# A change to a kernel

A Trainium2 kernel in Tile. Each change is traced through the code before it is run; then its result is given, and at the end why.

## The inputs

From the reference program:

~~~python
D_MODEL = 1024
BATCH = 1
SEQ = 1024
DEPTH = 1
HEAD_DIM = 64
NA_HEADS = 8
NA_WIDTH = NA_HEADS * HEAD_DIM
NA_KH = 8
NA_KW = 16
GRID_W = 64
SWA_Q_HEADS = 8
SWA_KV_HEADS = 2
SWA_WIDTH = SWA_Q_HEADS * HEAD_DIM
SWA_KV_WIDTH = SWA_KV_HEADS * HEAD_DIM
SWA_WINDOW = 128
SWA_BLOCK = 128
ROPE_THETA = 10000.0
MIX_WIDTH = NA_WIDTH + SWA_WIDTH
LN_EPS = 1e-5
MASK_VALUE = -1e30
SECTION_WIDTHS = (NA_WIDTH, NA_WIDTH, NA_WIDTH, NA_WIDTH, SWA_WIDTH, SWA_KV_WIDTH, SWA_KV_WIDTH, SWA_WIDTH)
IN_WIDTH = sum(SECTION_WIDTHS)
SPLIT_POINTS = tuple(sum(SECTION_WIDTHS[:i + 1]) for i in range(len(SECTION_WIDTHS) - 1))
DEEPNORM_ALPHA = (2.0 * DEPTH) ** 0.25
DEEPNORM_BETA = (8.0 * DEPTH) ** -0.25
kernel_name = "hymba_natten_swa_deepnorm_encoder"
_drawn_inputs = setup_inputs
def setup_inputs(seed: int = 0) -> dict:
    key = jax.random.key(seed)
    k_x, k_in, k_rpb, k_sink, k_out, k_g, k_b = jax.random.split(key, 7)
    x = jax.random.normal(k_x, (BATCH, SEQ, D_MODEL), jnp.float32)
    col_scale = jnp.concatenate([
        jnp.ones((2 * NA_WIDTH,), jnp.float32),
        jnp.full((NA_WIDTH,), DEEPNORM_BETA, jnp.float32),
        jnp.ones((NA_WIDTH + SWA_WIDTH + SWA_KV_WIDTH,), jnp.float32),
        jnp.full((SWA_KV_WIDTH,), DEEPNORM_BETA, jnp.float32),
        jnp.ones((SWA_WIDTH,), jnp.float32),
    ])
    w_in = jax.random.normal(k_in, (DEPTH, D_MODEL, IN_WIDTH), jnp.float32) * (D_MODEL ** -0.5) * col_scale
    rel_pos_bias = 0.02 * jax.random.normal(k_rpb, (DEPTH, NA_HEADS, 2 * NA_KH - 1, 2 * NA_KW - 1), jnp.float32)
    sink_logits = 0.5 * jax.random.normal(k_sink, (DEPTH, SWA_Q_HEADS), jnp.float32)
    w_out = jax.random.normal(k_out, (DEPTH, MIX_WIDTH, D_MODEL), jnp.float32) * (MIX_WIDTH ** -0.5) * DEEPNORM_BETA
    ln_gain = 1.0 + 0.02 * jax.random.normal(k_g, (DEPTH, D_MODEL), jnp.float32)
    ln_bias = 0.02 * jax.random.normal(k_b, (DEPTH, D_MODEL), jnp.float32)
    return {"x": x, "w_in": w_in, "rel_pos_bias": rel_pos_bias, "sink_logits": sink_logits,
            "w_out": w_out, "ln_gain": ln_gain, "ln_bias": ln_bias}
def setup_inputs(seed=0):
    import zlib
    import numpy as np
    out = dict(_drawn_inputs(seed))
    spreads = {}
    factors = {'rel_pos_bias': 64.0, 'sink_logits': 64.0, 'ln_gain': 7.316, 'ln_bias': 7.415}
    for name, (base, spread) in spreads.items():
        noise = np.random.default_rng([zlib.crc32(name.encode()), seed]).standard_normal(out[name].shape)
        drawn = base * np.exp(spread * noise) if base else spread * noise
        out[name] = __import__('jax').numpy.asarray(drawn.astype(out[name].dtype))
    for name, factor in factors.items():
        out[name] = (out[name] * factor).astype(out[name].dtype)
    return out
~~~

## The kernel

This version passes the check below. Parts that the changes do not touch are left out, as marked.

~~~python
from contextlib import ExitStack
import concourse.bass as bass
import concourse.tile as tile
from concourse import mybir
from concourse.masks import make_identity
F32 = mybir.dt.float32
F32R = mybir.dt.float32r
F16 = mybir.dt.float16
I32 = mybir.dt.int32
BF16 = mybir.dt.bfloat16
AF = mybir.ActivationFunctionType
ALU = mybir.AluOpType
S = 1024
D = 1024
HD = 64
GW = 64
ROWS = 16
KT = D // 128
ALPHA = 2.0 ** 0.25
EPS = 1e-5
NEG = -1e30
PSCALE = 2.0 ** 14
MSCALE = 2.0 ** -44
QSCALE = 2.0 ** -15
LTT, LPP, BP, BH, BR, ND, NA, NX, F1 = 1, 6, 2, 9, 5, 1, 1, 6, 0.2
NSPLIT, NP = 6, 2
ORDER = ["zb0", "zb1", "zb2", "kb", "qb0", "zb3", "qb1", "z0", "qb2", "k0", "qb3", "z1", "q0", "k1", "q1",
         "k2", "q2", "z2", "k3", "q3", "z3"]
NPRO = 6
NS = 21 - NPRO
NR = 8
FILL = ORDER[NPRO:]
FILL_AT = [0, 8, 17, 25, 33, 41, 49, 57, 66, 74, 81, 89, 97, 105, 112, 121, 123.5, 126, 128, 131, 136]
ZTAG = {"z3": "zv", "z1": "zc", "z2": "zs", "zb2": "zd", "z0": "ze"}
KO = (2, 3, 4, 5, 6, 7, 0, 1)
X1_AT = ((0,), (1,), (2,), (3, 4), (5,), (6, 7), (), ())
Z3_END = 119
WIN_AT = [186, 202, 218, 234]
VA_AT = [46, 49, 52, 55]
VA_STEP = [(0, 1, 1), (0, 1, 3), (1, 0, 1), (1, 0, 3)]
WO_TAG = ("wor", "wor", "raw", "raw") + ("wr",) * 5 + ("wor", "wor", "raw", "raw", "raw", "wr", "wr")
WO_SCAN = ((9, 2), (12, 4), (10, 6), (13, 8), (14, 10), (15, 13))
WO_PREV = {15: ("s", 9), 0: ("s", 10), 1: ("s", 15), 2: ("s", 12), 3: ("s", 13), 11: ("s", 14)}
WO_SCALE = 55
M_AT = [26, 42, 57, 80]
POP2_AT = (105, 112)
WO_AT = [67, 71, 75, 79, 84, 88, 93, 98]
WO_LD = [16, 22, 19, 25, 36, 39, 42, 45, 48, 112, 116, 28, 130, 130, 130, 130]
WP = 256
WIN0 = (0, 8, 24, 40)
WINW = (24, 32, 32, 24)
NROW = (11, 12)
NKEY = tuple(12 * w for w in WINW)
BOFF = (0, 23 * WINW[0], 23 * WINW[0], 23 * (WINW[0] + WINW[1]))
BTOT = 23 * (WINW[0] + WINW[1] + WINW[3])
ROPE_PERM = list(range(0, 16)) + list(range(32, 48)) + list(range(16, 32)) + list(range(48, 64))
SWAP = list(range(16, 32)) + list(range(0, 16))
def hybrid_block(ctx, tc, xT, x, wt, wv, wo, bias, sink, gain, lbias, cos, sin, bmask, out):
    nc = tc.nc
    PS = bass.MemoryType.PSUM
    const = ctx.enter_context(tc.tile_pool(name="const", bufs=1))
    big = ctx.enter_context(tc.tile_pool(name="big", bufs=8))
    wp = ctx.enter_context(tc.tile_pool(name="wp", bufs=3))
    zp = ctx.enter_context(tc.tile_pool(name="zp", bufs=1))
    dram = ctx.enter_context(tc.tile_pool(name="dram", bufs=1, space=bass.MemoryType.DRAM))
    ps2 = ctx.enter_context(tc.tile_pool(name="ps2", bufs=2, space=PS))
    ps1 = ctx.enter_context(tc.tile_pool(name="ps1", bufs=1, space=PS))
    def bank(tag):
        bufs = {"pj": 2, "s": 4, "t": 2}[tag]
        return (ps1 if bufs == 1 else ps2).tile([128, 512], F32, tag=tag, name=f"ps_{tag}", bufs=bufs)
    vd = dram.tile([4, S, 256], F16, name="vd")
    vwin = [dram.tile([4, ROWS, WINW[b] * 256], F16, name=f"vwin{b}") for b in range(4)]
    taken = [0]
    def big_tile(name, shape=(128, 2, 512), dt=F32R):
        n = taken[0]
        taken[0] += 1
        tag = "big" if n < 8 or 16 <= n < 24 or n >= 32 + NS else "big2"
        return big.tile(list(shape), dt, tag=tag, name=name)
    xh, xl, x16h, x16l = {}, {}, {}, {}
    for half in range(2):
        for k in range(KT):
            t = big_tile(f"x{half}{k}", dt=F32 if half else F32R)
            xh[half, k], xl[half, k] = t[:, 0, :], t[:, 1, :]
    zt = {}
    def zslot(name, tag="z"):
        return zp.tile([128, S], F32, tag=tag, name=name, bufs=3 if tag == "z" else 1)
    identf = const.tile([128, 128], F32, name="identf")
    make_identity(nc, identf)
    vb = zp.tile([128, 8, 2, 2, HD], F16, tag="zv", name="vb", bufs=1)
    vsc = const.tile([128, 1], F32, name="vsc")
    vrs = const.tile([128, 1], F32, name="vrs")
    zc = const.tile([128, 3], F32, name="zc")
    zi = const.tile([128, 2], F32, name="zi")
    mc = const.tile([128, 1], F32, name="mc")
    wom = const.tile([128, 16], F32, name="wom")
    wog = const.tile([128, 1], F32, name="wog")
    wos = const.tile([128, 1], F32, name="wos")
    yc = const.tile([128, 1], F32, name="yc")
    invt = const.tile([128, 2], F32, name="invt")
    NT = len(ORDER)
    unit = const.tile([128, 2], F32, name="unit")
    runit = const.tile([128, 2], F32, name="runit")
    xrs, xsc, wvs = unit[:, 0:1], runit[:, 0:1], runit[:, 1:2]
    vdq = const.tile([128, 1], F32, name="vdq")
    NW = NPRO + 1
    wm = const.tile([128, 2 * NPRO + NS], F32, name="wm")
    wg = const.tile([128, NW], F32, name="wg")
    wsc = const.tile([128, NW], F32, name="wsc")
    inv = const.tile([128, NW], F32, name="inv")
    sg = const.tile([128, 3], F32, name="sg")
    rsg = const.tile([128, 1], F32, name="rsg")
    junk = zp.tile([128, 2048], BF16, tag="ze", name="junk", bufs=1)
    warm = const.tile([128, 128], F16, name="warm")
    nc.vector.memset(warm, 0.0)
    ones = const.tile([128, 128], BF16, name="ones")
    nc.vector.memset(ones, 2.0 ** -13)
    bm = const.tile([128, 384], F32, name="bm")
    sk = const.tile([128, 8], F32, name="sk")
    nsk = const.tile([128, 8], F32, name="nsk")
    raws, parts, tiles = {}, {}, {}
    def stk(kind):
        if kind == "q":
            return tiles["kq"].tile([128, S], F16, tag="qs", name="qs", bufs=4)
        return tiles["kq"].tile([128, S], F16, tag="ks", name="ks", bufs=8)
    ENG = ("act", "dve", "pool", "sp")
    queues = {e: [] for e in ENG}
    clock = {"step": None}
    class Op:
        def __init__(self, eng, fn, deps, prio):
            self.eng, self.fn, self.deps, self.step = eng, fn, [d for d in deps if d is not None], None
            self.prio, self.born, self.lag = prio, clock["step"], 2 if eng == "sp" else 0
        def emit(self):
            self.fn()
            self.step = -1 if clock["step"] is None else clock["step"]
    def enq(eng, fn, *deps, prio=1, after=0):
        op = Op(eng, fn, deps, prio)
        if clock["step"] is not None:
            queues[eng].append(op)
        elif after:
            events.setdefault(ran[0] + after, []).append(op.emit)
        else:
            op.emit()
        return op
    ran, events = [0], {}
    def pop(eng, n, top=1, same=False):
        q = queues[eng]
        ready = [op for op in q if op.prio <= top and all(
            d.step is not None and d.step + d.lag < clock["step"] + (same and op.prio == 0 and d.eng == "act") for d in op.deps)]
        for op in sorted(ready, key=lambda op: op.prio)[:n]:
            q.remove(op)
            op.emit()
    def need(*ops):
        for op in ops:
            if op.step is None:
                need(*op.deps)
                queues[op.eng].remove(op)
                op.emit()
    NH = 2 * len(ORDER)
    NL = NH - 2 * NR
    def w_load(m):
        if m < NL:
            raw = wp.tile([128, 4, 128], F32, tag="wr", name=f"wr{m}", bufs=5)
            nc.sync.dma_start(raw, wt[m // 2, m % 2])
            raws[m] = raw
    def w_split(m):
        if m >= NH:
            return
        def hi():
            h = wp.tile([128, 4, 128], F16, tag="wh", name=f"wh{m}", bufs=4)
            l = wp.tile([128, 4, 128], F16, tag="wl", name=f"wl{m}", bufs=4)
            parts[m] = (h, l)
            nc.scalar.activation(h, raws[m], AF.Copy, scale=scale)
        def lo():
            h, l = parts[m]
            raw = raws.pop(m)
            nc.gpsimd.tensor_scalar(raw, raw, scale, 1.0, op0=ALU.mult, op1=ALU.mult)
            nc.gpsimd.tensor_sub(l, raw, h)
        g = min(m // 2, NPRO)
        scale = wsc[:, g:g + 1]
# ... lines 180 to 185 left out
    def w_scan(m):
        nc.scalar.activation(junk[:, :512], raws[m].rearrange("p k c -> p (k c)"), AF.Abs, accum_out=wm[:, m:m + 1])
# ... lines 188 to 190 left out
        ps = bank("t")
# ... lines 192 to 213 left out
    def own(kind, p, j):
        if (kind, p, j) not in stks:
            stks[kind, p, j] = stk(kind)
        return stks[kind, p, j]
    def split_hl(h, l, src, scaled, eng):
        def hi():
            if scaled:
                nc.scalar.activation(h(), src, AF.Copy, scale=QSCALE)
            else:
                nc.scalar.copy(h(), src)
        def lo():
            if scaled:
                nc.vector.scalar_tensor_tensor(l(), src, QSCALE, h(), op0=ALU.mult, op1=ALU.subtract)
            else:
                (nc.gpsimd if eng == "pool" else nc.vector).tensor_sub(l(), src, h())
        return hi, lo
    def split_q(p, half, src, dep=None):
        sl = slice(512 * half, 512 * half + 512)
        ops = []
# ... lines 233 to 241 left out
        return ops
    def split_k(p, half, src, dep=None):
        sl = slice(512 * half, 512 * half + 512)
        ops = []
# ... lines 246 to 251 left out
            def dup_(w, j=j, a=a, o=o):
                t = own(w, p, j)
                nc.gpsimd.tensor_copy(t[o, sl], t[a, sl])
# ... lines 255 to 261 left out
    def rope(ps, half):
        live = clock["step"] is not None
        sl = slice(512 * half, 512 * half + 512)
        eng, mul = ("pool", nc.gpsimd) if live else ("dve", nc.vector)
        raw = tiles["ap"].tile([128, 512], F32, tag="va", name="rp_raw", bufs=6)
        sw = tiles["ap"].tile([128, 512], F32, tag="va", name="rp_sw", bufs=6)
        o1 = enq("act", lambda: nc.scalar.activation(raw, ps, AF.Copy, scale=QSCALE), prio=0)
        o2 = enq("dve", lambda: nc.vector.stream_shuffle(sw, raw, SWAP), o1, after=2)
        o3 = enq(eng, lambda: mul.tensor_mul(raw, raw, tiles["cos"][:, sl]), o2, after=3)
        o4 = enq(eng, lambda: mul.tensor_mul(sw, sw, tiles["sin"][:, sl]), o2, after=3)
        o5 = enq(eng, lambda: mul.tensor_add(raw, raw, sw), o3, o4, after=4)
        return raw, o1, o5
# ... lines 274 to 301 left out
    def z_col(e):
        i = 0 if e in (4, 5, 6) else 1 if e == 7 else 2
        return zc[:, i:i + 1]
    groups = []
    def new_group():
        if len(groups) >= 2:
            need(*groups[-2])
        return bank("pj")
# ... lines 310 to 364 left out
    def run_to(c):
        while ran[0] < c:
            pump(1)
            ran[0] += 1
            for fn in events.pop(ran[0], ()):
                fn()
    def pump(n):
        while n > 0 and fill:
            try:
                next(fill[0])
                n -= 1
            except StopIteration:
                fill.pop(0)
    ordered = ExitStack()
    with ExitStack() as vctx:
        vp = vctx.enter_context(tc.tile_pool(name="vp", bufs=2))
        vw = vctx.enter_context(tc.tile_pool(name="vw", bufs=1))
        wvh, wvl = [], []
        wvm = vw.tile([128, KT], F32, name="wvm")
        ps = bank("t")
        for _ in range(26):
            nc.tensor.matmul(ps[:, :128], warm, warm, start=True, stop=True)
        wraw, xraw, nst = {}, {}, [0]
        def wv_stage(k):
            nst[0] += 1
            return vp.tile([128, 640], F32, tag=("wvr", "vt")[(nst[0] - 1) // 3 % 2], name="wvraw", bufs=3)
        def load_x(half, k, cuts=(0, 512)):
            raw = xraw[k] = vp.tile([128, 512], F32, tag="xr", name="xraw", bufs=4)
            for a, b in zip(cuts, cuts[1:]):
                nc.sync.dma_start(raw[:, a:b], xT[half, k, :, a:b])
                yield
            for a, b in zip(cuts, cuts[1:]):
                (nc.scalar.copy if len(cuts) == 2 else nc.vector.tensor_copy)(xh[half, k][:, a:b], raw[:, a:b])
                yield
            for a, b in zip(cuts, cuts[1:]):
                nc.vector.tensor_sub(xl[half, k][:, a:b], raw[:, a:b], xh[half, k][:, a:b].bitcast(F32))
                yield
        def load_wv(k, cuts=(0, 640)):
            raw = wraw[k] = wv_stage(k)
            for a, b in zip(cuts, cuts[1:]):
                nc.sync.dma_start(raw[:, a:b], wv[k, :, a:b])
                yield
            h = vw.tile([128, 640], F32R, name=f"wvh{k}")
            l = vw.tile([128, 640], F32R, name=f"wvl{k}")
            wvh.append(h)
            wvl.append(l)
            for a, b in zip(cuts, cuts[1:]):
                nc.scalar.copy(h[:, a:b], raw[:, a:b])
                yield
            for a, b in zip(cuts, cuts[1:]):
                (nc.gpsimd if k >= 6 else nc.vector).tensor_sub(l[:, a:b], raw[:, a:b], h[:, a:b].bitcast(F32))
                yield
        def first_tiles():
            xr = vp.tile([128, 512], F32, tag="xr", name="xraw", bufs=4)
            wr = wv_stage(0)
            h = vw.tile([128, 640], F32R, name="wvh0")
            l = vw.tile([128, 640], F32R, name="wvl0")
            wvh.append(h)
            wvl.append(l)
            for a in (0, 256):
                if a == 0:
                    nc.sync.dma_start(wr[:, :320], wv[0, :, :320])
                nc.sync.dma_start(xr[:, a:a + 256], xT[0, 0, :, a:a + 256])
            nc.sync.dma_start(wr[:, 320:], wv[0, :, 320:])
            xa, xb = xh[0, 0], xl[0, 0]
            for a in range(2):
                xs, ws = slice(256 * a, 256 * a + 256), slice(320 * a, 320 * a + 320)
                nc.scalar.copy(h[:, ws], wr[:, ws])
                nc.vector.tensor_copy(xa[:, xs], xr[:, xs])
                nc.vector.tensor_sub(xb[:, xs], xr[:, xs], xa[:, xs].bitcast(F32))
                nc.vector.tensor_sub(l[:, ws], wr[:, ws], h[:, ws].bitcast(F32))
        def wv_sum(k):
            nc.scalar.activation(junk[:, :640], wvh[k].bitcast(F32), AF.Abs, accum_out=wvm[:, k:k + 1])
        def interleave(*gens):
            gens = list(gens)
            while gens:
                gens = [g for g in gens if next(g, g) is not g]
        def v_mms(ps, t, a, k, passes=(0, 1, 2)):
            ts = slice(128 * (t % 4), 128 * (t % 4) + 128)
            cs = slice(320 * a, 320 * a + 320)
            for i in passes:
                if t < 4:
                    lh, rh = ((xh[0, k], wvh[k]), (xl[0, k], wvh[k]), (xh[0, k], wvl[k]))[i]
                else:
                    (xa, xb), (wa, wb) = (x16h[1, k], x16l[1, k]), wv16[k]
                    lh, rh = ((xa, wa), (xb, wa), (xa, wb))[i]
                ko = KO if t >= 4 else range(KT)
                nc.tensor.matmul(ps[:, :320], lh[:, ts], rh[:, cs],
                                 start=(k == ko[0] and i == 0), stop=(k == ko[-1] and i == 2))
        AXX = mybir.AxisListType.X
        xm = const.tile([128, 16], F32, name="xm")
        def x_max(half, k):
            i = 8 * half + k
            nc.vector.tensor_reduce(xm[:, i:i + 1], xh[half, k] if half else xh[half, k].bitcast(F32), axis=AXX, op=ALU.max,
                                    apply_absolute_value=True)
        def x1_load(k):
            nc.sync.dma_start(xh[1, k], xT[1, k])
        least = vw.tile([32, 2], F32, name="least")
        nc.gpsimd.memset(least[:, 0:1], 2.0 ** -16)
        nc.gpsimd.memset(least[:, 1:2], 2.0 ** -30)
        def scales():
            g2 = vw.tile([128, 2], F32, name="g2")
            ta, tb = (vw.tile([128, 2, 32], F32, name=f"t{n}") for n in "ab")
            m4 = vw.tile([32, 2, 4], F32, name="m4")
# ... lines 469 to 480 left out
        wq = [zslot(f"wq{i}") for i in range(3)] + [zslot("wq3", "zc"), zslot("wq4", "zs"), zslot("wq5", "zd")]
        wq = [t.bitcast(F16)[:, 640 * i:640 * i + 640] for t in wq for i in range(3)]
        wv16 = [(wq[2 * k], wq[2 * k + 1]) for k in range(KT)]
        def wv_again(k):
            wraw[k] = wv_stage(k)
            nc.sync.dma_start(wraw[k], wv[k])
        def wv_hi(k):
            nc.scalar.activation(wv16[k][0], wraw[k], AF.Copy, scale=wvs)
        def wv_lo(k):
            h, l = wv16[k]
            nc.vector.scalar_tensor_tensor(l, wraw.pop(k), wvs, h, op0=ALU.mult, op1=ALU.subtract)
            if k in (2, 3):
                wv_again(k - 2)
        def x0_again(k):
            xraw[k] = vp.tile([128, 512], F32, tag="xr", name="xraw2", bufs=4)
            nc.sync.dma_start(xraw[k], xT[0, k])
        def x16_part(half, k):
            raw = xh[1, k] if half else xraw.pop(k)
            if (half, k) not in x16h:
                for j in (k // 2,) if half else (2, 3, 0, 1):
                    t = big_tile(f"xf{half}{2 * j}", (128, 2, 2, 512), F16)
                    for i in range(2):
                        x16h[half, 2 * j + i], x16l[half, 2 * j + i] = t[:, i, 0, :], t[:, i, 1, :]
            h, l = x16h[half, k], x16l[half, k]
            nc.scalar.activation(h, raw, AF.Copy, scale=xsc)
            nc.vector.scalar_tensor_tensor(l, raw, xsc, h, op0=ALU.mult, op1=ALU.subtract)
            if not half and k >= 4:
                x0_again(k - 4)
        v32 = [vw.tile([128, 640], F32, name=f"v32_{t}") for t in range(8)]
        vm = vw.tile([128, 8], F32, name="vm")
        def v_out(ps, t, a, eng="act"):
            cs = slice(320 * a, 320 * a + 320)
            if t >= 4:
                nc.scalar.activation(v32[t][:, cs], ps[:, :320], AF.Copy, scale=vdq)
            else:
                (nc.scalar.copy if eng == "act" else nc.vector.tensor_copy)(v32[t][:, cs], ps[:, :320])
        def v_max(t):
            nc.vector.tensor_reduce(vm[:, t:t + 1], v32[t], axis=AXX, op=ALU.max, apply_absolute_value=True)
        tags = ("pj", "pj", "s", "s", "t", "t", "s", "s")
        banks = [bank(t) for t in tags]
        ordered.enter_context(tc.manual_schedule())
        first_tiles()
        interleave(load_x(0, 1), load_wv(1))
        for k in range(KT):
            if k + 2 < KT:
                gens = load_x(0, k + 2), load_wv(k + 2)
                for i in range(2):
                    for g in gens:
                        next(g)
            for j in X1_AT[k]:
                x1_load(j)
            wv_sum(k)
# ... lines 533 to 538 left out
            for a in range(2):
                for ts in ((0, 1), (2, 3)) if k == 0 else ((0, 1, 2, 3),) if k < KT - 1 else ((0,), (1,), (3,), (2,)):
                    for ps in (0,), (1,), (2,):
                        for t in ts:
                            v_mms(banks[2 * t + a], t, a, k, ps)
        x_max(0, 7)
        x_max(1, 6)
        x_max(1, 7)
        scales()
        for m in range(5):
            w_load(m)
        nc.sync.dma_start(bm, bmask)
        nc.sync.dma_start(sk, sink)
        def ahead(i):
            if i < KT:
                k = KO[i]
                wv_hi(k)
                x16_part(1, k)
                wv_lo(k)
        wv_hi(KO[0])
        x16_part(1, KO[0])
        for i, eng in ((0, "act"), (2, "act"), (6, "dve"), (1, "dve"), (3, "act"), (7, "act")):
            v_out(banks[i], i // 2, i % 2, eng)
        wv_lo(KO[0])
        ahead(1)
        v_out(banks[4], 2, 0)
        ahead(2)
        v_out(banks[5], 2, 1)
        nc.vector.tensor_mul(vdq, unit[:, 0:1], unit[:, 1:2])
        part = {i: bank(tags[i]) for i in (0, 1, 2, 3, 6, 7)}
        for i, k in enumerate(KO):
            ahead(i + 3)
            if 1 <= i < 5:
                w_scan(i - 1)
            if i >= 3:
                x16_part(0, (i + 1) % KT)
            for ps in ((0,), (1,), (2,)) if i < 2 else ((0, 1, 2),):
                for a in range(2):
                    for t in (0, 1, 3):
                        v_mms(part[2 * t + a], 4 + t, a, k, ps)
            if i in (4, 6):
                w_scale(i // 2 - 2)
# ... lines 581 to 583 left out
        def sum_load(i):
            if i < NS:
                sums[i] = big_tile(f"ws{i}", (128, 2, 4, 128), F32)
                nc.sync.dma_start(sums[i], wt[NPRO + i].rearrange("h p k c -> p h k c"))
        for i in range(4):
            sum_load(i)
        for t in (0, 1, 3):
            for a in range(2):
                v_out(part[2 * t + a], 4 + t, a)
        nc.vector.tensor_scalar_mul(nsk, sk, -1.0)
        for a in range(2):
            ps = bank(tags[4 + a])
            for k in KO:
                v_mms(ps, 6, a, k)
# ... lines 598 to 608 left out
        v_max(6)
        def table_load(nm, src, tag):
            tiles[nm] = zslot(nm, tag)
            nc.sync.dma_start(tiles[nm], src)
        vg = vw.tile([128, 1], F32, name="vg")
        def v_scale():
            nc.vector.tensor_reduce(vg, vm, axis=AXX, op=ALU.max)
            ps = bank("s")
            nc.tensor.transpose(ps[:, :128], vg.to_broadcast([128, 128]), identf)
            nc.vector.tensor_reduce(vg, ps[:, :128], axis=AXX, op=ALU.max)
            nc.vector.tensor_scalar_max(vg, vg, 2.0 ** -100)
            nc.vector.tensor_scalar(vg.bitcast(I32), vg.bitcast(I32), 0x7F800000, None, op0=ALU.bitwise_and)
            nc.vector.tensor_scalar_mul(vsc, vg, 2.0 ** -14)
            nc.vector.reciprocal(vrs, vsc)
            nc.vector.tensor_scalar_mul(vsc, vsc, 1.0 / PSCALE)
        vts = {}
        def v_part(t):
            if t > 0:
                vt, v3 = vts.pop(t - 1)
                nc.vector.scalar_tensor_tensor(vt[:, :, 1, :], v3, vrs, vt[:, :, 0, :], op0=ALU.mult, op1=ALU.subtract)
                nc.vector.tensor_copy(vb[:, t - 1], vt[:, 8:10])
                nc.sync.dma_start(
                    vd[:, 128 * (t - 1):128 * t, :].rearrange("q p e -> p q e"),
                    vt[:, 0:8].rearrange("p (q h) i e -> p q (h i e)", h=2))
            if t < 8:
                vt = vp.tile([128, 10, 2, HD], F16, tag=("vt", "wvr")[t % 2], name=f"vt{t}", bufs=3)
                v3 = v32[t].rearrange("p (h e) -> p h e", e=HD)
                nc.scalar.activation(vt[:, :, 0, :], v3, AF.Copy, scale=vrs)
                vts[t] = vt, v3
        def sum_w(i):
            t, c = sums[i].rearrange("p h k c -> p (h k c)"), 2 * NPRO + i
            if i >= NS - NR:
                for h in range(2):
                    raws[2 * (NPRO + i) + h] = sums[i][:, h]
            if i not in (1, 4, 7):
                nc.scalar.activation(junk[:, :1024], t, AF.Abs, accum_out=wm[:, c:c + 1])
            else:
                nc.vector.tensor_reduce(wm[:, c:c + 1], t, axis=AXX, op=ALU.add, apply_absolute_value=True)
            sum_load(i + 4)
        def at(c, fn, *a):
            events.setdefault(c, []).append(lambda: fn(*a))
        at(16, v_scale)
        at(20, table_load, "cos", cos, "zc")
# ... lines 652 to 656 left out
        at(219, w_scale, NPRO)
        fill.extend(project(n) for n in ORDER[:NPRO])
        run_to(100)
    rawp = ctx.enter_context(tc.tile_pool(name="rawp", bufs=3, reuse_waits="tile"))
    actx = ExitStack()
    tiles["kq"] = actx.enter_context(tc.tile_pool(name="kq", bufs=4, reuse_waits="tile"))
    ap = actx.enter_context(tc.tile_pool(name="ap", bufs=3, reuse_waits="tile"))
    tiles["ap"] = ap
    va = {}
    def window(b):
        bulk["last"] = bulk["step"]
        nc.sync.dma_start(vwin[b], vd.rearrange("q (r c) e -> q r (c e)", c=GW)[
            :, :, 256 * WIN0[b]:256 * (WIN0[b] + WINW[b])])
    def gather_v(p, b):
        w = WINW[b]
        t = ap.tile([128, 4, 256], F16, tag="va", name=f"va{p}_{b}", bufs=6)
        bulk["last"] = bulk["step"]
        nc.sync.dma_start(t[:4 * w], vwin[b][p].rearrange("(g i) (c e) -> (i c) g e", g=4, e=256))
        va[p, b] = t
    def unit_list():
        us = []
        for p in range(4):
            for j in range(2):
                for i in range(8):
                    us.append(("b", p, j, i, i % 2 == 1))
        for p in range(4):
            for j in range(2):
                for b in range(4):
                    for half in range(2):
                        us.append(("a", p, j, (b, half), half == 1))
        return us
    units = unit_list()
    split = [ap.tile([128, 3, 2, 128], F16, name=f"split{i}", bufs=1) for i in range(NSPLIT)]
    sns = [ap.tile([128, 388], F32, name=f"sn{i}", bufs=1) for i in range(2)]
    for t in split:
        nc.gpsimd.memset(t, 0.0)
    LD = 7
    bulk = {"last": None, "step": None}
    st = {}
    on = {}
    def geom(u):
        g, p, j, t, _ = u
        if g == "a":
            b, half = t
            w = WINW[b]
            return NKEY[b], [4 * w] * 3
        lo, hi = max(t - 1, 0), min(t + 2, 8)
        return 128 * (hi - lo), [128] * (hi - lo)
    def stage_load(u, i):
        g, p, j, t, _ = u
        n, _c = geom(u)
        if g == "a":
            b, half = t
            if half == 0 and b != 2:
                bulk["last"] = clock["step"] + 1
                bt = ap.tile([128, 23 * WINW[1]], F32, tag="bs", name="bias", bufs=BR)
                o, m = BOFF[b], 23 * WINW[b]
                nc.sync.dma_start(bt[:, :m], bias[2 * p + j, :, o:o + m])
                bv = bt[:, :m]
                ld = Op("sp", None, [], 1)
                ld.step = i
                op = enq("pool", lambda: nc.gpsimd.tensor_scalar(bv, bv, rsg, -1.0, op0=ALU.mult, op1=ALU.mult),
                         ld, prio=0)
                st["bias"] = bt, op
            o = 11 * WINW[b] * half
            st[u, "b"] = st["bias"][0][:, o:o + NROW[half] * WINW[b]], st["bias"][1]
    def stage_qk(u):
        g, p, j, t, _ = u
        n, _c = geom(u)
        ps = bank("s")
        m, end = n, 384
        if g == "a":
            b, half = t
            m, end = NROW[half] * WINW[b], 384 if half else 384 - WINW[1]
            q = stks["q", p, j][:, 512 * half + 128 * b:512 * half + 128 * b + 128]
            sl = [stks[w, p, j].rearrange("p (r c) -> p r c", c=GW)[
                :, 4 * half:4 * half + NROW[half], WIN0[b]:WIN0[b] + WINW[b]] for w in ("kh", "kl")]
            bias_t, op = st.pop((u, "b"))
            need(op)
            init = 3e38
        else:
            q = stks["q", f"b{p}", j][:, 128 * t:128 * t + 128]
            lo = max(t - 1, 0) * 128
            kv = p // 2
            sl = [stks[w, "b", kv][:, lo:lo + n] for w in ("kh", "kl")]
            bias_t = bm[:, 128 if t == 0 else 0:(128 if t == 0 else 0) + n]
            h = 2 * p + j
            init = nsk[:, h:h + 1]
        nc.tensor.matmul(ps[:, :m], q, sl[0], start=True, stop=False)
        nc.tensor.matmul(ps[:, :m], q, sl[1], start=False, stop=True)
        s0 = sns[units.index(u) % 2]
        sn = s0[:, end - m:]
        if g == "b" and t < 2:
            nc.vector.tensor_copy(s0[:, 384:385], nsk[:, h:h + 1])
        elif units.index(u) == 64:
            nc.vector.memset(s0[:, 384 - WINW[1]:384], -NEG)
        nm = ap.tile([128, 1], F32, tag="nm", name="nm", bufs=6)
        c = min(p, 1) if g == "b" else 2
        nc.vector.tensor_tensor_reduce(sn[:, :m], ps[:, :m], bias_t, sg[:, c:c + 1], init,
                                       op0=ALU.add, op1=ALU.min, accum_out=nm)
        st[u, "sn"] = sn
        st[u, "ps"] = ps
        st[u, "nm"] = nm
    def stage_exp(u):
        n, _c = geom(u)
        m = n + 1 if u[0] == "b" else n
        sn, nm = st.pop((u, "sn")), st.pop((u, "nm"))
        pt = st.pop((u, "ps"))
        k = units.index(u) % 4
        if k == 0:
            st["sm"] = ap.tile([128, 4], F32, tag="sm", name="sm", bufs=4)
        sm = st["sm"]
        st[units.index(u) // 4, "sm"] = sm
        nc.scalar.activation(pt[:, :m], sn[:, :m], AF.Exp, bias=nm, scale=-1.0, accum_out=sm[:, k:k + 1])
        st[u, "p"] = pt
    def stage_tr(u):
        g, p, j, t, _ = u
        n, ch = geom(u)
        pt = st.pop((u, "p"))
        c, m = ch[0], len(ch)
        hl = split[units.index(u) % NSPLIT]
        src = pt[:, :n].rearrange("p (k c) -> p k c", c=c)
        nc.scalar.activation(hl[:, :m, 0, :c], src, AF.Copy, scale=PSCALE)
        nc.vector.scalar_tensor_tensor(hl[:, :m, 1, :c], src, PSCALE, hl[:, :m, 0, :c],
                                       op0=ALU.mult, op1=ALU.subtract)
        tr = ap.tile([128, 6, 128], F16, tag="tr", name="tr", bufs=BH)
        nc.sync.dma_start(tr[:, :2 * m, :], hl[:, :m].rearrange("p k i c -> p (k i c)"), transpose=True)
        st[u, "tr"] = tr
    def quad(q):
        g, p, j, t, _ = units[4 * q]
        return g, p, j, t // 4 if g == "b" else t[0] // 2
    def stage_pv(q):
        ps = st[q, "o"] = bank("t")
        for m in range(4):
            u = units[4 * q + m]
            g, p, j, t, _ = u
            n, ch = geom(u)
            tr = st.pop((u, "tr"))
            c = ch[0]
            mms = []
            for i in range(len(ch)):
                if g == "a":
                    b, half = t
                    v = [va[p, b][:c, i + half, 128 * j + 64 * e:128 * j + 64 * e + 64] for e in range(2)]
                else:
                    v = [vb[:, max(t - 1, 0) + i, p // 2, e, :] for e in range(2)]
                ph, pl = tr[:c, 2 * i, :], tr[:c, 2 * i + 1, :]
                mms += [(ph, v[0]), (ph, v[1]), (pl, v[0])]
            for i, (a, b_) in enumerate(mms):
                nc.tensor.matmul(ps[:, HD * m:HD * m + HD], a, b_, start=(i == 0), stop=(i == len(mms) - 1))
    gate_ops = {}
    def stage_on(q):
        g, p, j, h = quad(q)
        ps = st.pop((q, "o"))
        ri = ap.tile([128, 4], F32, tag="ri", name="ri", bufs=4)
        nc.vector.reciprocal(ri, st.pop((q, "sm")))
        if j == 0:
            on[g, p, h] = ap.tile([128, 4, 2, HD], F32, tag="on", name="on", bufs=2)
        o, src = on[g, p, h][:, :, j, :], ps[:, :4 * HD].rearrange("p (m e) -> p m e", e=HD)
        rb = ri.unsqueeze(2).to_broadcast([128, 4, HD])
        if g == "a":
            nc.vector.tensor_mul(o, src, rb)
            return
        nc.vector.scalar_tensor_tensor(o, src, z_col(4 + p), rb, op0=ALU.mult, op1=ALU.mult)
        z = zt[4 + p].rearrange("p (t j e) -> p t j e", j=2, e=HD)[:, 4 * h:4 * h + 4, j, :]
        gate_ops.setdefault(4 + p, []).append(enq("pool", lambda: nc.gpsimd.tensor_mul(z, z, o), prio=0.6))
    def stage_ot(q):
        g, p, j, h = quad(q)
        if j == 0 or g == "b":
            return
        need(*stk_ops.get(f"z{p}", ()))
        ps = bank("t")
        o = on.pop((g, p, h))
        for i in range(4):
            nc.tensor.transpose(ps[:, 128 * i:128 * i + 128], o[:, i].rearrange("p h e -> p (h e)"), identf)
        for i in range(2):
            b = 2 * h + i
            z = zt[p].rearrange("p (r c) -> p r c", c=GW)[:, :, 16 * b:16 * b + 16]
            src = ps[:, 256 * i:256 * i + 256].rearrange("p (r c) -> p r c", c=16)
            nc.vector.scalar_tensor_tensor(z, src, z_col(p), z, op0=ALU.mult, op1=ALU.mult)
    for b in range(4):
        at(WIN_AT[b], window, b)
    run_to(48 * NPRO)
    fill.extend(project(n) for n in FILL)
    FILL_N = [48] * len(FILL) + [9, 9, 6, 12, 24]
    pumped = [0]
    def pump_to(u):
        n = 0
        for k, c in enumerate(FILL_N):
            u0, u1 = FILL_AT[k], FILL_AT[k + 1]
            n += int(c * min(max((u - u0) / (u1 - u0), 0), 1))
        pump(n - pumped[0])
        pumped[0] = max(n, pumped[0])
    mh, ml = {}, {}
    EO = (4, 5, 6, 7, 0, 1, 2, 3)
    def m_alloc(e):
        if e >= 4:
            t = zt[e].bitcast(F16).rearrange("p (t i c) -> p t i c", i=2, c=128)
            mh[e], ml[e] = t[:, :, 0, :], t[:, :, 1, :]
        else:
            t = tiles["fp"].tile([128, 2, S], F16, tag="m", name=f"m{e}", bufs=4)
            mh[e], ml[e] = t[:, 0, :].rearrange("p (t c) -> p t c", c=128), t[:, 1, :].rearrange("p (t c) -> p t c", c=128)
    def m_split(e, sl, hi, lo):
        z = zt[e].rearrange("p (t c) -> p t c", c=128)[:, sl]
        hi(mh[e][:, sl], z)
        lo(ml[e][:, sl], z, mh[e][:, sl])
    WO_SEQ = [(e, a) for a in range(2) for e in EO[:4]] + [(e, a) for e in EO[4:] for a in range(2)]
    wo_parts = {}
    wo_raw = {}
    def wo_load(n, scan=False):
        tag = ("wor" if n in (9, 10, 15) else "raw") if scan else WO_TAG[n]
        pool, bufs = (rawp, 3) if tag == "raw" else (wp, {"wr": 5, "wor": 2}[tag])
        raw = pool.tile([128, 512], F32, tag=tag, name=f"wor{n}", bufs=bufs)
        e, a = WO_SEQ[n]
        nc.sync.dma_start(raw, wo[e, :, 512 * a:512 * a + 512])
        wo_raw[("s", n) if scan else n] = raw
    wo_ops = {}
    def wo_scan(n, scan=False):
        def act():
            raw = wo_raw.pop(("s", n))
            nc.scalar.activation(raw, raw, AF.Abs, accum_out=wom[:, n:n + 1])
        def dve():
            nc.vector.tensor_reduce(wom[:, n:n + 1], wo_raw[n], axis=mybir.AxisListType.X, op=ALU.add,
                                    apply_absolute_value=True)
        load = load_ops["wo", ("s", n) if scan else n]
        wo_ops["s", n] = enq("act", act, load) if scan else enq("dve", dve, load)
    def wo_scale():
        need(*[wo_ops["s", n] for n in range(16)])
        ps = bank("t")
        nc.tensor.matmul(ps[:, :16], ones, wom.bitcast(BF16)[:, 1::2], start=True, stop=True)
        nc.vector.tensor_reduce(wog, ps[:, :16], axis=mybir.AxisListType.X, op=ALU.max)
        nc.vector.tensor_scalar_max(wog, wog, 2.0 ** -30)
        nc.vector.tensor_scalar(wog.bitcast(I32), wog.bitcast(I32), 0x7F800000, None, op0=ALU.bitwise_and)
        nc.vector.tensor_scalar(wos.bitcast(I32), wog.bitcast(I32), 0x7F800000, None, op0=ALU.bitwise_xor)
        nc.vector.tensor_scalar(yc, wog, mc, 1.0, op0=ALU.mult, op1=ALU.mult)
    def wo_split(n):
        def hi():
            if n % 2 == 0:
                if n < 8:
                    t = big_tile(f"wo{n}", (128, 2, 2, 512), F16)
                else:
                    t = tiles["fp"].tile([128, 2, 2, 512], F16, tag="wo", name=f"wo{n}", bufs=4)
                for i in range(2):
                    wo_parts[n + i] = [t[:, i, 0, :], t[:, i, 1, :]]
            if hi_eng == "act":
                nc.scalar.activation(wo_parts[n][0], wo_raw[n], AF.Copy, scale=wos)
            else:
                nc.vector.tensor_scalar_mul(wo_parts[n][0], wo_raw[n], wos)
        def lo():
            h, l = wo_parts[n]
            raw = wo_raw.pop(n)
            if q == "dve":
                nc.vector.scalar_tensor_tensor(l, raw, wos, h, op0=ALU.mult, op1=ALU.subtract)
            else:
                nc.gpsimd.tensor_scalar(raw, raw, wos, 1.0, op0=ALU.mult, op1=ALU.mult)
                nc.gpsimd.tensor_sub(l, raw, h)
# ... lines 913 to 918 left out
    def m_queue(e):
# ... lines 920 to 923 left out
        for h in range(2):
            hr = whole[:, 4 * h:4 * h + 4] if e == 7 else ap.tile([128, 4, 2, 128], F16, tag="bs", name=f"hr{e}{h}", bufs=BR)
# ... lines 926 to 931 left out
    LT, LP = LTT, LPP
    LO = LP + 4
    Q30 = LP + 3 + 4 * (len(units) // 4 - 2)
    NU = len(units)
    def out_mms(t, a, ps, es, c=(0, 512)):
        o, w = c
        cs = slice(o, o + w)
        ps = ps[:, o:o + w]
# ... lines 940 to 949 left out
    def out_head(ts, es, tag):
        for t in ts:
            if tag == "pj":
                obank[t, 0] = new_group()
                groups.append([])
            elif tag is not None:
                obank[t, 0] = bank(tag)
        for e in es:
            for t in ts:
                yield from out_mms(t, 0, obank[t, 0], [e])
    def final():
        actx.close()
        fp = ctx.enter_context(tc.tile_pool(name="fp", bufs=2, reuse_waits="tile"))
        eps = fp.tile([128, 1], F32, name="eps", bufs=1)
# ... lines 964 to 976 left out
        def x_load(t):
            if t < 8:
                xrs[t] = fp.tile([128, D], F32, tag="xr", name="xr", bufs=NX)
                nc.sync.dma_start(xrs[t], x[t])
                nc.scalar.activation(xrs[t], xrs[t], AF.Copy, scale=ALPHA)
        def residual(t, a, ps, c=(0, 512)):
            if a == 0:
                stats[t] = fp.tile([128, 8, 6], F32, tag="stats", name="stats")
            o, w = c
            xv = xrs[t][:, 512 * a + o:512 * a + o + w]
            nc.vector.scalar_tensor_tensor(xv, ps[:, o:o + w], yc, xv, op0=ALU.mult, op1=ALU.add)
            b = 128 if t == 7 else 512
            for i in range(w // b):
                nc.vector.bn_stats(stats[t][:, (512 * a + o) // b + i, :], xv[:, b * i:b * i + b])
        def row_stats(t):
            mv = fp.tile([128, 2], F32, tag="mv", name="mv")
            nc.vector.bn_aggr(mv, stats[t][:, :8 if t == 7 else 2, :])
            sd = fp.tile([128, 1], F32, tag="sd", name="sd")
            nc.scalar.activation(sd, mv[:, 1:2], AF.Sqrt, bias=eps)
            return mv, sd
        def row_scale(mv, sd):
            rstd = fp.tile([128, 1], F32, tag="rstd", name="rstd")
            nc.vector.reciprocal(rstd, sd)
            nmr = fp.tile([128, 1], F32, tag="nmr", name="nmr")
            nc.vector.scalar_tensor_tensor(nmr, mv[:, 0:1], -1.0, rstd, op0=ALU.mult, op1=ALU.mult)
            return rstd, nmr
        HP, H0, H1 = slice(0, WP), slice(WP, WP + 256), slice(WP + 256, 1024)
        def norm_ahead(t):
            nc.gpsimd.tensor_mul(xrs[t][:, HP], xrs[t][:, HP], gb[:, HP])
        def norm_last(t):
# ... lines 1007 to 1012 left out
            dr, dn = (fp.tile([128, 128], F32, name=n, bufs=1) for n in ("dr", "dn"))
# ... lines 1014 to 1023 left out
        def norm(t):
# ... lines 1025 to 1034 left out
            nc.gpsimd.tensor_add(xr[:, h1], xr[:, h1], bb[:, h1])
            nc.sync.dma_start(out[ts, h1], xr[:, h1])
        for t in range(NX):
            x_load(t)
        def finish(t, a, ps):
            residual(t, a, ps)
            halves.setdefault(t, set()).add(a)
            for n in range(normed[0], t + 1):
                if n < 7 and len(halves.get(n, ())) == 2:
                    norm(n)
                    x_load(n + NX)
                    normed[0] += 1
        halves, normed = {}, [0]
        for t, tag in ((0, "t"), (1, "t"), (2, "s")):
            obank[t, 1] = bank(tag)
            list(out_mms(t, 1, obank[t, 1], EO[:4]))
        for e in EO[4:]:
            for t, a in sorted(obank):
                list(out_mms(t, a, obank[t, a], [e]))
                if e == EO[-1]:
                    finish(t, a, obank[t, a])
        tags = iter(("pj", "t", "pj", "t", "s", "s", "s", "s"))
        for t, a in ((3, 1), (4, 1), (5, 0), (5, 1), (6, 0), (6, 1)):
            ps = bank(next(tags))
            list(out_mms(t, a, ps, EO))
            finish(t, a, ps)
        ps = bank(next(tags))
        list(out_mms(7, 0, ps, EO))
        residual(7, 0, ps)
        pn = bank("t")
        norm_ahead(7)
        for c, tag in (((0, 256), "s"), ((256, 128), "pj"), ((384, 128), "pj")):
            ps = bank(tag)
            list(out_mms(7, 1, ps, EO, c))
            residual(7, 1, ps, c)
        with tc.manual_schedule():
            norm_last(7)
    fill.extend((out_head((0,), EO[:3], "pj"), out_head((1,), EO[:3], "pj"),
                 out_head((0, 1), EO[3:4], None), out_head((2,), EO[:4], "s"),
                 out_head((3, 4), EO[:4], "s")))
    gain_tile = []
    def gain_load():
        gain_tile.append(big_tile("gb", (128, D), F32))
        nc.sync.dma_start(gain_tile[0], gain.partition_broadcast(128))
    clock["step"] = 0
    for i in range(-LD, NU + LO):
        if 0 <= i + LD < NU:
            stage_load(units[i + LD], i)
        if i < 0:
            continue
# ... lines 1085 to 1087 left out
        if i in VA_AT:
            gather_v(0, VA_AT.index(i))
        for n, at_ in WO_SCAN:
            if at_ == i:
                load_ops["wo", ("s", n)] = enq("sp", lambda n=n: wo_load(n, True), wo_ops.get(WO_PREV.get(n) if n == 15 else None))
                wo_scan(n, True)
        for n in range(16):
            if WO_LD[n] == i:
# ... lines 1096 to 1100 left out
        if i == WO_SCALE:
            wo_scale()
        for n in range(len(WO_AT)):
            if WO_AT[n] == i:
                wo_split(n)
        if i == 131:
            enq("sp", gain_load)
        if i in M_AT:
            m_queue(4 + M_AT.index(i))
        if bulk["last"] != i or (queues["sp"] and i - queues["sp"][0].born > 2):
            pop("sp", 1 if i < 118 else 3)
        if i < NU:
            u = units[i]
            if u[3] in (0, 4):
                need(*stk_ops[f"b{u[1]}", u[2], u[3] // 4])
            if u[3] == (0, 0):
                need(*stk_ops[u[1], u[2], 0], *stk_ops[u[1], u[2], 1])
            stage_qk(u)
        q, m = divmod(i - LP - 3, 4)
        if i >= Q30 + 2:
            q, m = (NU // 4 - 2, i - Q30 - 2) if i < Q30 + 4 else divmod(i - LP - 3, 4)
        elif i >= Q30:
            q, m = -1, 0
        if m == 0 and 0 <= q - 1 < NU // 4:
            stage_ot(q - 1)
        if m == 0 and 0 <= q < NU // 4:
            stage_pv(q)
        if i > Z3_END:
            pop("dve", 1, 0)
        if 0 <= i - LT < NU:
            stage_tr(units[i - LT])
        pop("act", 1, 0)
        pump_to(i + F1)
        if 0 <= q < NU // 4:
            g, p, j, h = quad(q)
            if g == "a" and p < 3 and (j, h, m) in VA_STEP:
                gather_v(p + 1, VA_STEP.index((j, h, m)))
        if m == 1 and 0 <= q < NU // 4:
            stage_on(q)
        pop("dve", ND if i < POP2_AT[1] else 2, same=True)
        if i < NU:
            stage_exp(units[i])
        pop("act", NA if i < POP2_AT[0] and len(queues["act"]) < 5 else 2)
        pop("pool", NP)
        pump_to(i + 1)
    pump(10 ** 6)
# ... lines 1147 to 1150 left out
def _host(inputs):
# ... lines 1152 to 1174 left out
    for half in range(2):
        for b in (0, 1, 3):
            r, c = rr + 8 * half, cc + 16 * b
            kr = np.repeat(np.arange(NROW[half]) + 4 * half, WINW[b])
            kc = np.tile(np.arange(WINW[b]) + WIN0[b], NROW[half])
# ... lines 1180 to 1193 left out
    sg = np.tile(np.repeat([-1.0, 1.0], 16), 2)
    arr["cos"] = np.tile(c[f], (2, 1)).astype(np.float32)
    arr["sin"] = np.tile(s[f] * sg[:, None], (2, 1)).astype(np.float32)
# ... lines 1197 to 1199 left out
_NAMES = ["xT", "x", "wt", "wv", "wo", "bias", "sink", "gain", "lbias", "cos", "sin", "bmask"]
def kernel(**inputs):
# ... lines 1202 to 1206 left out
    for name in _NAMES:
        a = host[name]
        arrays[f"in_{name}"] = a
        args.append(nc.dram_tensor(f"in_{name}", a.shape, mybir.dt.from_np(a.dtype), kind="ExternalInput").ap())
    o = nc.dram_tensor("out_0", (1024, 1024), F32, kind="ExternalOutput").ap()
    with tile.TileContext(nc, schedule_with_timeline_sim=True) as tc, ExitStack() as ctx:
        hybrid_block(ctx, tc, *args, o)
    r = run_bass_kernel_spmd(nc, [arrays], core_ids=[0])
    return r.results[0]["out_0"].reshape(1, 1024, 1024)
~~~

## The check

Each version is built for the chip and then run in the instruction-level simulator with its race detector on. The run must end, and the outputs must be finite and agree with the reference within bounds. A version can fail by a data race, a semaphore race, a deadlock, NaN or inf, wrong values, a read of memory that it has not written, or a refusal by the build. The simulator fills memory that was never written with NaN and refuses most reads of bytes that still belong to an earlier tile. Tile gives a tile its slot at its first write; tiles of one tag take their slots in the order in which the code first writes them, while other ready work may be reordered; a deadlock over slots is found when the kernel is built. The race detector takes semaphore waits and drains, with what follows from them, as order. Queue order serves between TensorE's matmuls and transposes, except in the row-tile case below; on another engine it does not order a compute instruction's write after an earlier compute instruction's read, whatever the distance. It also counts as data races, when nothing orders them, two engines on one PSUM bank and 32-partition quadrant, reads included; two matmuls from different row tiles of one tiling mode into one bank and quadrant; and two Pool instructions in which different Q7 cores both read or both write the same 16 partitions, the cores being counted from each operand's start partition. A wait on an engine's compute instruction covers its earlier compute instructions. Most reads of SBUF or PSUM bytes last written under another tensor's name are refused, padding included.

## Change 1, to the kernel above

~~~diff
--- before.py
+++ after.py
@@ -22,8 +22,8 @@
 PSCALE = 2.0 ** 14
 MSCALE = 2.0 ** -44
 QSCALE = 2.0 ** -15
-LTT, LPP, BP, BH, BR, ND, NA, NX, F1 = 1, 6, 2, 9, 5, 1, 1, 6, 0.2
-NSPLIT, NP = 6, 2
+LTT, LPP, BP, BH, BR, ND, NA, NX, F1 = 1, 6, 2, 4, 5, 1, 1, 6, 0.2
+NSPLIT, NP = 3, 2
 ORDER = ["zb0", "zb1", "zb2", "kb", "qb0", "zb3", "qb1", "z0", "qb2", "k0", "qb3", "z1", "q0", "k1", "q1",
          "k2", "q2", "z2", "k3", "q3", "z3"]
 NPRO = 6
@@ -64,10 +64,16 @@
     zp = ctx.enter_context(tc.tile_pool(name="zp", bufs=1))
     dram = ctx.enter_context(tc.tile_pool(name="dram", bufs=1, space=bass.MemoryType.DRAM))
     ps2 = ctx.enter_context(tc.tile_pool(name="ps2", bufs=2, space=PS))
-    ps1 = ctx.enter_context(tc.tile_pool(name="ps1", bufs=1, space=PS))
+    halves_s = []
+    def pair_bank():
+        return ps2.tile([128, 2, 512], F32, tag="s", name="ps_s", bufs=2)
     def bank(tag):
-        bufs = {"pj": 2, "s": 4, "t": 2}[tag]
-        return (ps1 if bufs == 1 else ps2).tile([128, 512], F32, tag=tag, name=f"ps_{tag}", bufs=bufs)
+        if tag == "s":
+            if not halves_s:
+                t = pair_bank()
+                halves_s.extend((t[:, 0, :], t[:, 1, :]))
+            return halves_s.pop(0)
+        return ps2.tile([128, 512], F32, tag=tag, name=f"ps_{tag}", bufs=2)
     vd = dram.tile([4, S, 256], F16, name="vd")
     vwin = [dram.tile([4, ROWS, WINW[b] * 256], F16, name=f"vwin{b}") for b in range(4)]
     taken = [0]
@@ -517,7 +523,7 @@
         def v_max(t):
             nc.vector.tensor_reduce(vm[:, t:t + 1], v32[t], axis=AXX, op=ALU.max, apply_absolute_value=True)
         tags = ("pj", "pj", "s", "s", "t", "t", "s", "s")
-        banks = [bank(t) for t in tags]
+        banks = {i: bank(tags[i]) for i in (0, 1, 2, 6, 3, 7, 4, 5)}
         ordered.enter_context(tc.manual_schedule())
         first_tiles()
         interleave(load_x(0, 1), load_wv(1))
@@ -565,7 +571,7 @@
         ahead(2)
         v_out(banks[5], 2, 1)
         nc.vector.tensor_mul(vdq, unit[:, 0:1], unit[:, 1:2])
-        part = {i: bank(tags[i]) for i in (0, 1, 2, 3, 6, 7)}
+        part = {i: bank(tags[i]) for i in (0, 1, 2, 6, 3, 7)}
         for i, k in enumerate(KO):
             ahead(i + 3)
             if 1 <= i < 5:
@@ -686,7 +692,7 @@
                         us.append(("a", p, j, (b, half), half == 1))
         return us
     units = unit_list()
-    split = [ap.tile([128, 3, 2, 128], F16, name=f"split{i}", bufs=1) for i in range(NSPLIT)]
+    split = [ap.tile([128, 6, 2, 128], F16, name=f"split{i}", bufs=1) for i in range(NSPLIT)]
     sns = [ap.tile([128, 388], F32, name=f"sn{i}", bufs=1) for i in range(2)]
     for t in split:
         nc.gpsimd.memset(t, 0.0)
@@ -723,7 +729,9 @@
     def stage_qk(u):
         g, p, j, t, _ = u
         n, _c = geom(u)
-        ps = bank("s")
+        if units.index(u) % 2 == 0:
+            st["pair"] = pair_bank()
+        ps = st["pair"][:, units.index(u) % 2, :]
         m, end = n, 384
         if g == "a":
             b, half = t
@@ -756,6 +764,7 @@
                                        op0=ALU.add, op1=ALU.min, accum_out=nm)
         st[u, "sn"] = sn
         st[u, "ps"] = ps
+        st[units.index(u) // 2, "pair"] = st["pair"]
         st[u, "nm"] = nm
     def stage_exp(u):
         n, _c = geom(u)
@@ -768,20 +777,33 @@
         sm = st["sm"]
         st[units.index(u) // 4, "sm"] = sm
         nc.scalar.activation(pt[:, :m], sn[:, :m], AF.Exp, bias=nm, scale=-1.0, accum_out=sm[:, k:k + 1])
-        st[u, "p"] = pt
-    def stage_tr(u):
-        g, p, j, t, _ = u
-        n, ch = geom(u)
-        pt = st.pop((u, "p"))
-        c, m = ch[0], len(ch)
-        hl = split[units.index(u) % NSPLIT]
-        src = pt[:, :n].rearrange("p (k c) -> p k c", c=c)
-        nc.scalar.activation(hl[:, :m, 0, :c], src, AF.Copy, scale=PSCALE)
-        nc.vector.scalar_tensor_tensor(hl[:, :m, 1, :c], src, PSCALE, hl[:, :m, 0, :c],
-                                       op0=ALU.mult, op1=ALU.subtract)
-        tr = ap.tile([128, 6, 128], F16, tag="tr", name="tr", bufs=BH)
-        nc.sync.dma_start(tr[:, :2 * m, :], hl[:, :m].rearrange("p k i c -> p (k i c)"), transpose=True)
-        st[u, "tr"] = tr
+    def stage_tr(k):
+        pt = st.pop((k, "pair"))
+        two = [units[2 * k], units[2 * k + 1]]
+        hl = split[k % NSPLIT]
+        tr = ap.tile([128, 12, 128], F16, tag="tr", name="tr", bufs=BH)
+        sizes = [geom(u) for u in two]
+        if sizes[0] == sizes[1]:
+            n, ch = sizes[0]
+            c, m = ch[0], len(ch)
+            parts_ = [(pt[:, :, :n].rearrange("p u (k c) -> p u k c", c=c),
+                       hl.rearrange("p (u k) i c -> p u k i c", u=2)[:, :, :, :, :c], slice(None))]
+            at_ = (0, 3)
+        else:
+            at_ = (0, 3) if sizes[0][0] > sizes[1][0] else (3, 0)
+            parts_ = []
+            for j in range(2):
+                n, ch = sizes[j]
+                o, m = at_[j], len(ch)
+                parts_.append((pt[:, j, :n].rearrange("p (k c) -> p k c", c=128), hl[:, o:o + m], None))
+        for src, dst, f in parts_:
+            h, l = (dst[:, :, :, 0, :], dst[:, :, :, 1, :]) if f is not None else (dst[:, :, 0, :], dst[:, :, 1, :])
+            nc.scalar.activation(h, src, AF.Copy, scale=PSCALE)
+            nc.vector.scalar_tensor_tensor(l, src, PSCALE, h, op0=ALU.mult, op1=ALU.subtract)
+        w = 2 * (len(sizes[0][1]) + len(sizes[1][1]))
+        nc.sync.dma_start(tr[:, :w, :], hl.rearrange("p k i c -> p (k i c)")[:, :128 * w], transpose=True)
+        for j in range(2):
+            st[two[j], "tr"] = tr[:, 2 * at_[j]:]
     def quad(q):
         g, p, j, t, _ = units[4 * q]
         return g, p, j, t // 4 if g == "b" else t[0] // 2
@@ -1127,8 +1149,8 @@
             stage_pv(q)
         if i > Z3_END:
             pop("dve", 1, 0)
-        if 0 <= i - LT < NU:
-            stage_tr(units[i - LT])
+        if 0 <= i - LT < NU and (i - LT) % 2 == 1:
+            stage_tr((i - LT) // 2)
         pop("act", 1, 0)
         pump_to(i + F1)
         if 0 <= q < NU // 4:
~~~

### Trace

**Step 1. The hunks in order.**
- Constants: `BH` 9→4, the buffer count of tag `tr`; `NSPLIT` 6→3, the number of `split` tiles.
- Pools: `ps1` goes. Tag `s` becomes `pair_bank()`, a `[128, 2, 512]` F32 tile with two slots. `bank("s")` hands out halves through the list `halves_s`.
- `banks`: the order becomes 0,1,2,6,3,7,4,5, now a dict.
- `part`: the order becomes 0,1,2,6,3,7.
- `split`: six chunk blocks per tile instead of three.
- `stage_qk`: takes its own `pair_bank()` on even units and uses half `index % 2`; stores `st[index // 2, "pair"]`.
- `stage_exp`/`stage_tr`: one split and one DMA transpose per pair of units.
- Main loop: `stage_tr` runs only when `i - LT` is odd.

**Step 2. Space.** PSUM: `pj` takes 2 banks, `s` 2 × 2, `t` 2, so 8 in all, as before. SBUF: `split` is 3 × 6 × 2 × 128 × 2 B = 9216 B, against 6 × 3 × 2 × 128 × 2 = 9216 B. `tr` is 4 × 12 × 128 × 2 = 12288 B, against 9 × 6 × 128 × 2 = 13824 B. Nothing grows.

**Step 3. Chunk placement in `stage_tr`.** Band pair 0 has sizes 256 and 384, so `at_ = (3, 0)`: unit 1 lies in blocks 0–2, unit 0 in 3–4, and `w = 2*(2+3) = 10` covers blocks 0–4. Pair 3 (units 6, 7) has 384 and 256, so `at_ = (0, 3)` and again w = 10. Middle pairs have three chunks each, w = 12. In group a both halves of one `b` have equal `NKEY`; c is 96 or 128 and the destination is cut by `:c`. The padding is covered by the `memset` of each `split` tile. `stage_pv` reads `tr[:c, 2*i, :]` through the slice starting at `2 * at_[j]`, which matches. Indices close.

**Step 4. Operands.** The ACT Copy reads `[128, 2, 3, c]` from PSUM across two banks; the Trainium skill's page on advanced details says one instruction may read multiple PSUM banks on trn2. The DVE instruction has one PSUM input (`src`) and one SBUF input (`h`), within the one-PSUM-input rule. Each matmul still targets one half, thus one bank. Legal.

**Step 5. `tr` with four slots.** Pair 2q is transposed at i = 4q+2, then 4q+4, 4q+6, 4q+8; `stage_pv(q)` runs at i = 4q+9, before the next transpose at 4q+10. At most four live. Near the end, quad 30 is moved to i = Q30+2 = 131 with pairs 60–63 live, still four. Closed.

**Step 6. `s` halves in the prologue.** `banks` puts 2,6 in pair A and 3,7 in pair B. `part` again uses 2,6 in A' and 3,7 in B'. `v_out` reads 0,2,6,1,3,7 before any matmul on `part`, so A and B are released in time. Eight halves are taken, and `halves_s` is empty afterwards.

**Step 7. Who takes the next half?** `v_scale`, at event 16, has `ps = bank("s")`. `halves_s` is empty, so a new pair tile C is made and half 0 is returned; half 1 stays in `halves_s`. `v_scale` is called once. Question: who uses half 1 of C, and when?

`stage_qk` does not use `bank("s")`; it calls `pair_bank()` directly and ignores the list. The other printed callers are `out_head((2,), EO[:4], "s")`, `out_head((3, 4), ..., "s")`, and `final`. `FILL_AT[18]` is 128, so the first of these runs at i ≥ 128, after the last `stage_qk` at i = 127. It pops half 1 of C, a tile made before the attention started. Some callees (`project`, `evac`, `project_rows`) are partly left out; a single unseen `bank("s")` there would alter the parity. The printed projection group uses `bank("pj")`, and `w_scale` uses `bank("t")`.

**Step 8. Consequence for the slots.** A tile's release depends on all its accessors. C was written in `v_scale`, so it holds one of two `s` slots; its last accessors are the matmuls and `finish` of output tile 2. So the attention has one slot.
- i = 0: `st["pair"] = pair_bank()`, pair 0 takes the one free slot; unit 0 writes half 0.
- i = 1: unit 1 writes half 1. `(i - LT) % 2 == 1` gives 0 % 2, so no `stage_tr`.
- i = 2: `stage_qk(units[2])` comes first and makes pair 1. Its matmul needs a slot. Pair 0 is still to be read by `stage_tr(0)`, which is called later in the same trip.

So pair 1's first write, in code order, precedes the last read of pair 0, and C is freed only by code after unit 127.

**Step 9. Can reordering save it?** `stage_tr(0)` needs only the exponentials of units 0 and 1, so a free scheduler could bring it ahead of the matmul. But `ordered.enter_context(tc.manual_schedule())` is entered before `first_tiles()`, and `ordered` is an `ExitStack` made outside the `vctx` block, so leaving that block does not close it. Its close is not in the printed lines; the loop's hand-placed interleaving and a further `with tc.manual_schedule()` inside `final` fit a close just before `final`. In written order the wait at i = 2 comes before the instructions that would end it: a cycle over slots.

If the order were free, `final` has a second tight place: (3,0) and (4,0) fill a new pair D, and (2,1) needs another pair while C holds (2,0) and D holds (3,0), (4,0) up to `finish`. Free reordering could get past that one too.

**Step 10. Without the leftover half, would the loop run?** With both slots rotating, pair k at i = 2k needs pair k−2, whose `stage_tr` was at i = 2k−2. That closes. The rotation itself was sized rightly; only the leftover half breaks it.

**Step 11. Races.** `stage_qk(2k+1)` writes one bank while `stage_exp(2k)` touches the other bank of the same tile; different banks do not collide. `stage_tr(k)` touches both after both exponentials. The `split` reuse distance is three pairs, with dependencies tracked per tile. No race found.

**Step 12. Weighing.** The first thing met is the half of tile C held by `halves_s` across the whole attention. With two slots, one is taken, and pair 1's matmul waits for a release written after it. In manual order this holds on every schedule and would be found when the kernel is built. The uncertainty is an unseen `bank("s")` that evens the count, or an earlier close of `ordered`. The forecast is a slot deadlock.

Verdict before the run: it deadlocks (chance of passing: 11 in 100).

### Result

The version deadlocked.

~~~text
DeadlockException: Deadlock detected!
Tile ps_s_2091 (needed by I-2092, InstMatmult from kernel.py::753) is waiting for a slot of tag 's' of pool 'ps2' (bufs=2); all of that tag's slots are held by ps_s_2062, ps_s_946.
If the tiles on a line above must be live at the same time, raise bufs= for their tag or give some of them another tag.
  line 1234, in kernel: with tile.TileContext(nc, schedule_with_timeline_sim=True) as tc, ExitStack() as ctx:
~~~

## Trying a fix

Steps 7 and 8 found it. ps_s_946 is likely their tile C, kept by `halves_s`; ps_s_2062 is pair 0, and ps_s_2091 is pair 1, needed by InstMatmult I-2092. A repair can drop any prologue leftover before the first `stage_qk`.

~~~diff
--- before.py
+++ after.py
@@ -1099,4 +1099,5 @@
         gain_tile.append(big_tile("gb", (128, D), F32))
         nc.sync.dma_start(gain_tile[0], gain.partition_broadcast(128))
+    halves_s.clear()
     clock["step"] = 0
     for i in range(-LD, NU + LO):
~~~

With the list emptied, tile C has no access after the prologue, so both slots rotate through the pairs. Afterwards (2,0) and (3,0) share one pair, (4,0) and (2,1) the next, then (6,0) and (6,1), then both halves of tile 7: eight halves, each old pair finished before its slot is needed. PSUM stays at eight banks. An unseen `bank("s")` or a refusal of the four-dimensional split operands remains the risk. Chance of passing: 80 in 100.

The patched version passed the check.

The pass confirms that an unclaimed half was the fault and that the check finds no deadlock or race in the patched version; it does not identify ps_s_946, which the try rightly calls likely, and the patched version was not run on a chip. The patch cures the fault and gives up only an unused half. The forecast's "both halves of tile 7" is inexact: of (7, 1), columns 0 to 255 take tag `s`, and the rest take `pj`.

## Why change 1 failed

The deciding rule comes from how Tile releases tiles: a tile keeps its slot until all its accessors are done, and both halves of a pair are one tile. An access to either half, however late, holds both banks. In the kernel before the change each `s` bank was its own tile, four slots in all, so no leftover existed.

On a chip. The build stops while the instructions are being ordered, so no program exists and nothing reaches a chip.

The trace in hindsight. The forecast was right. Steps 7 and 8 decided it: the unclaimed half leaves the attention one slot.

Step 9 rested on an unprinted close of `ordered`; the stop fits written order, since a free order could have run `stage_tr(0)` first. The doubt in step 7 about an unseen `bank("s")` that evens the count is answered by the message and the one-line repair, for the code before the attention.

The tight place that step 9 named in `final` is gone in the patched version: (2,0) and (3,0) share one pair, (4,0) and (2,1) the next, so two slots suffice.

To carry over. When single-bank tiles become halves of a shared tile handed out from a list, count the requests to each phase boundary: an unclaimed half that a much later request pops keeps the whole slot until that later use is done, and until then code that bypasses the list has one slot fewer.
